# A change to a kernel

A Trainium2 kernel in Tile for eight cores. Each change is traced through the code before it is run; then its result is given, and at the end why.

## The inputs

From the reference program:

~~~python
D_MODEL = 1024
BATCH = 1
SEQ = 512
DEPTH = 2
N_EVEN = (DEPTH + 1) // 2
N_ODD = DEPTH // 2
A_HEADS = 8
A_HEAD_DIM = 64
IDX_HEADS = 4
IDX_DIM = 64
TOPK_MAX = 256
Q_BLOCK = 128
B_HEADS = 4
B_DK = 64
B_DV = 128
GLA_RANK = 16
GLA_TAU = 16.0
GLA_CHUNK = 64
C_WIDTH = D_MODEL
CONV_WIDTH = 31
REL_BUCKETS = 32
REL_MAX_EXACT = 16
REL_MAX_DIST = 128
EPS = 1e-6
A_W = A_HEADS * A_HEAD_DIM
B_KW = B_HEADS * B_DK
B_VW = B_HEADS * B_DV
EVEN_SPLIT = [A_W, A_W, A_W, A_W,
              IDX_HEADS * IDX_DIM, IDX_DIM, IDX_HEADS,
              B_KW, B_KW, B_VW, B_VW, GLA_RANK]
EVEN_COLS = int(sum(EVEN_SPLIT))
ODD_SPLIT = [C_WIDTH, C_WIDTH, C_WIDTH]
ODD_COLS = int(sum(ODD_SPLIT))
MIX_W = A_W + B_VW
kernel_name = "hybrid_dsa_gla_conformer_block"
_drawn_inputs = setup_float32
def setup_float32(seed: int = 0) -> dict:
    key = jax.random.key(0)
    ks = jax.random.split(key, 20)
    f32 = jnp.float32
    nrm = lambda k, shape, s: jax.random.normal(k, shape, f32) * s
    return {
        "x": nrm(ks[0], (BATCH, SEQ, D_MODEL), 1.0),
        "rel_bias": nrm(ks[1], (REL_BUCKETS, A_HEADS), 0.5),
        "norm_even": 1.0 + nrm(ks[2], (N_EVEN, D_MODEL), 0.02),
        "w_in_even": nrm(ks[3], (N_EVEN, D_MODEL, EVEN_COLS), D_MODEL ** -0.5),
        "w_gla_lr": nrm(ks[4], (N_EVEN, GLA_RANK, B_KW), GLA_RANK ** -0.5),
        "b_gla_lr": nrm(ks[5], (N_EVEN, B_KW), 0.1),
        "gla_norm": 1.0 + nrm(ks[6], (N_EVEN, B_DV), 0.02),
        "w_out_even": nrm(ks[7], (N_EVEN, MIX_W, D_MODEL), MIX_W ** -0.5),
        "norm_odd": 1.0 + nrm(ks[8], (N_ODD, D_MODEL), 0.02),
        "w_in_odd": nrm(ks[9], (N_ODD, D_MODEL, ODD_COLS), D_MODEL ** -0.5),
        "conv_w": nrm(ks[10], (N_ODD, CONV_WIDTH, C_WIDTH), CONV_WIDTH ** -0.5),
        "conv_b": nrm(ks[11], (N_ODD, C_WIDTH), 0.02),
        "conv_ln_g": 1.0 + nrm(ks[12], (N_ODD, C_WIDTH), 0.02),
        "conv_ln_b": nrm(ks[13], (N_ODD, C_WIDTH), 0.02),
        "w_out_odd": nrm(ks[14], (N_ODD, C_WIDTH, D_MODEL), C_WIDTH ** -0.5),
        "norm_f": 1.0 + nrm(ks[15], (D_MODEL,), 0.02),
    }
def setup_float32(seed=0):
    import zlib
    import numpy as np
    out = dict(_drawn_inputs(seed))
    spreads = {}
    factors = {'norm_even': 2.949,
     'b_gla_lr': 2.97,
     'gla_norm': 6.568,
     'norm_odd': 6.336,
     'conv_b': 4.409,
     'conv_ln_g': 7.643,
     'conv_ln_b': 8.0,
     'norm_f': 2.864}
    for name, (base, spread) in spreads.items():
        noise = np.random.default_rng([zlib.crc32(name.encode()), seed]).standard_normal(out[name].shape)
        drawn = base * np.exp(spread * noise) if base else spread * noise
        out[name] = __import__('jax').numpy.asarray(drawn.astype(out[name].dtype))
    for name, factor in factors.items():
        out[name] = (out[name] * factor).astype(out[name].dtype)
    return out
def setup_inputs():
    return {k: jnp.asarray(v).astype(jnp.bfloat16) for k, v in setup_float32(0).items()}
~~~

## The kernel

This version passes the check below.

~~~python
import math
from contextlib import ExitStack
import numpy as np
import ml_dtypes
from concourse import mybir
import concourse.bass as bass
from concourse.replica_groups import PhysicalAddress, get_dma_mask_from_physical, logical_to_physical_core_id
BF = mybir.dt.bfloat16
F32 = mybir.dt.float32
I16 = mybir.dt.int16
AF = mybir.ActivationFunctionType
OP = mybir.AluOpType
AX = mybir.AxisListType
ALL = ("core_a", "core_b", "hbm")
GRP = [list(range(8))]
EPS = 1e-6
NEG = -30000.0
def input_shard_spec():
    return {
        "x": (None, ALL, None),
        "conv_w": (None, None, ALL),
        "conv_b": (None, ALL),
    }
def _bucket(d):
    if d < 16:
        return d
    v = np.float32(np.log(np.float32(d) / np.float32(16))) / np.float32(math.log(8.0)) * np.float32(16)
    return min(16 + int(np.float32(v)), 31)
def _consts():
    cb = np.zeros((128, 343), np.float32)
    for j in range(2):
        cb[64 * j : 64 * j + 64, 0:64] = np.arange(64)[:, None] <= np.arange(64)[None, :]
    for hp in range(4):
        for j in range(2):
            for b in range(16):
                cb[32 * hp + 16 * j + b, 167 + 64 * j + 63 - b] = 1.0
    le = lambda t: -(np.arange(64)[:, None] <= np.asarray(t)[None, :]).astype(np.float32)
    t = np.arange(64)
    mid = np.array([15, 47])
    cb[:64, 64:128] = le(t) - le(mid[t // 32])
    cb[:64, 128:130] = le(mid)
    cb[:64, 130:132] = le([63, 63]) - le(mid)
    cb[:64, 132:134] = le([47, 47]) - le(mid)
    cb[:64, 134:135] = le([63])
    cb[:, 135:167] = np.tile(np.eye(32), (4, 1))
    oh = np.zeros((33, 1024), np.float32)
    for u in range(1024):
        d = 511 - u
        oh[32 if d < 0 else _bucket(d), u] = 1.0
    tab = np.zeros((8, 16), np.float32)
    for c in range(8):
        tab[c, :8] = np.arange(8) < c
        tab[c, 8] = 64 * c
        tab[c, 9] = 64 * c - 320
    b16 = lambda a: a.astype(ml_dtypes.bfloat16)
    return b16(cb), b16(oh), tab
def kernel(tc, ins, outs):
    nc = tc.nc
    V, S, G, T = nc.vector, nc.scalar, nc.gpsimd, nc.tensor
    out = outs[0]
    cb_np, oh_np, tab_np = _consts()
    cb_d = nc.inline_tensor(cb_np, name="kc_bf")
    oh_d = nc.inline_tensor(oh_np, name="kc_oh")
    tab_d = nc.inline_tensor(tab_np, name="kc_tab")
    rdram = nc.dram_tensor("relbias_tab", [8, 1024], BF)
    ET = mybir.EngineType
    def gated(inst, dep):
        tc.add_manual_dep(inst.ins, dep.name, mybir.DependencyInfo(mybir.DependencyClass.Sync, mybir.DependencyReason.DATA), reason="queue order")
    with tc.sbuf_pool(name="sb", bufs=1) as P, tc.sbuf_pool(name="sw", bufs=4) as PW, tc.psum_pool(name="psl", bufs=4) as PL, tc.psum_pool(
        name="psa", bufs=4
    ) as PA, tc.manual_schedule(engines={ET.PE, ET.SP, ET.Activation, ET.DVE, ET.Pool}), ExitStack() as es:
        TAGS = {"junk0": "jk", "junk1": "jk", "junk2": "jk"}
        for a, b in (
            ("xg", "thg"),
            ("xh", "tht"),
            ("rl0", "dc"),
            ("rl1", "dg_"),
            ("bias", "nn"),
            ("cp", "sc"),
            ("oh", "x1"),
            ("rsb", "pay"),
            ("xl", "hn1"),
            ("wgb", "vc"),
            ("az", "ln"),
            ("ez", "thl"),
            ("lz", "sl_"),
            ("nz", "xf"),
        ):
            TAGS[a] = TAGS[b] = "sh_" + a
        def st(shape, dt, name):
            if name in ("wk", "wv", "wq", "wqk", "wvb", "wga"):
                return PW.tile(shape, dt, name=name, tag="w8")
            return P.tile(shape, dt, name=name, tag=TAGS.get(name, name))
        def ps(shape, name, dt=F32):
            return PA.tile(shape, dt, name=name, tag="ps")
        def psl(shape, name, dt=F32):
            return PL.tile(shape, dt, name=name, tag="psl")
        kiA = st([64, 8, 64], F32, "kiA")
        kTA = st([128, 8, 256], BF, "kTA")
        vA = st([128, 4, 512], BF, "vA")
        kvA = st([128, 8, 260], BF, "kvA")
        h1x = [st([128, 8, 128], BF, f"h1{j}") for j in range(4)]
        rec = st([128, 8, 128], BF, "rec")
        y0 = st([128, 8, 256], BF, "y0")
        y1 = st([128, 8, 256], BF, "y1")
        for t in (y0, y1):
            G.memset(t[:], 0.0)
        RX = dict(kiA=kiA, kTA=kTA, vA=vA, kvA=kvA, rec=rec, y0=y0, y1=y1)
        RX.update({f"h1{j}": t for j, t in enumerate(h1x)})
        cc = es.enter_context(tc.collective(replica_groups=GRP, shared_outs=[t[:] for t in RX.values()], sems=len(RX)))
        SEM = dict(zip(RX, cc.sems))
        mhalf = st([128, 1], F32, "mhalf")
        V.memset(mhalf[:], -0.5)
        epsc = st([128, 1], F32, "epsc")
        V.memset(epsc[:], EPS)
        S.preload_act_table_set("natural_log_exp_and_others")
        x2 = st([128, 512], BF, "x2")
        nc.sync.dma_start(out=x2[0:64, :], in_=ins["x"][0, :, 0:512])
        S.dma_start(out=x2[64:128, :], in_=ins["x"][0, :, 512:1024])
        vecg = st([8, 128], BF, "vecg")
        S.dma_start(out=vecg[:], in_=ins["norm_even"][0].rearrange("(k p) -> k p", p=128))
        we = ins["w_in_even"][0].rearrange("(k p) n -> p k n", p=128)
        wkw = st([128, 8, 68], BF, "wkw")
        nc.sync.dma_start(out=wkw[:], in_=we[:, :, 2304:2372])
        wqi = st([128, 8, 256], BF, "wqi")
        nc.sync.dma_start(out=wqi[:], in_=we[:, :, 2048:2304])
        cb = st([128, 343], BF, "cb")
        S.dma_start(out=cb[:], in_=cb_d[:, :])
        wglr = st([17, 256], BF, "wglr")
        S.dma_start(out=wglr[0:16, :], in_=ins["w_gla_lr"][0])
        S.dma_start(out=wglr[16:17, :], in_=ins["b_gla_lr"][0:1, :])
        dif = st([128, 256], F32, "dif")
        G.iota(dif[:], [[1, 256]], base=0, channel_multiplier=-1, allow_small_or_imprecise_dtypes=True)
        tb = st([128, 256], F32, "tb")
        for u in range(2):
            sl = slice(64 * u, 64 * u + 64)
            G.iota(tb[sl, :], [[1, 256]], base=1 + 256 * u, channel_multiplier=0, allow_small_or_imprecise_dtypes=True)
        G.tensor_scalar(tb[:], tb[:], -(2.0 ** -110), None, OP.mult)
        idt = st([128, 128], BF, "idt")
        wz = st([128, 512], BF, "wz")
        V.memset(wz[:], 0.0)
        V.tensor_scalar(idt[:], dif[:, 0:128], 0.0, None, OP.is_equal)
        ident = idt[:]
        id32 = st([128, 128], F32, "id32")
        V.tensor_scalar(id32[:], dif[:, 0:128], 0.0, None, OP.is_equal)
        pairm = st([128, 2, 64], F32, "pairm")
        V.tensor_tensor(
            pairm[:], id32[:, 0:64].unsqueeze(1).to_broadcast([128, 2, 64]), id32[:, 64:128].unsqueeze(1).to_broadcast([128, 2, 64]), OP.add
        )
        ones32 = st([64, 128], F32, "ones32")
        V.memset(ones32[:], 1.0)
        def spin(n, name):
            p_ = ps([128, 512], "spin" + name)
            for i in range(n):
                T.matmul(p_[:], lhsT=wz[:, 0:128], rhs=wz[:], start=True, stop=True)
        spin(6, "0")
        pid = nc.sync.partition_id()
        tab = st([128, 16], F32, "tab")
        nc.sync.dma_start(out=tab[:], in_=tab_d[bass.ds(pid, 1), :].to_broadcast([128, 16]))
        relb = st([33, 8], BF, "relb")
        V.memset(relb[32:33, :], NEG)
        G.dma_start(out=relb[0:32, :], in_=ins["rel_bias"][:, :])
        oh = st([33, 1024], BF, "oh")
        G.dma_start(out=oh[:], in_=oh_d[:, :])
        i2 = st([128, 2, 2, 64], BF, "i2")
        i2l = i2[:, 0].rearrange("p a c -> p (a c)")
        i2u = i2[:, 1].rearrange("p a c -> p (a c)")
        tri = cb[:, 0:64]
        rev = cb[:, 167:343]
        cum = cb[0:64, 64:135]
        ones_k = st([128, 128], BF, "ones_k")
        V.memset(ones_k[:], 1.0 / 1024.0)
        def rms_scale(ss, name):
            pt = ps([128, 1], name + "_ps")
            T.matmul(pt[:], lhsT=pairm[:].rearrange("p a t -> p (a t)"), rhs=ss[:], start=True, stop=True)
            ms = st([128, 1], F32, name + "_ms")
            V.tensor_scalar(ms[:], pt[:], 1.0 / 1024.0, EPS, OP.mult, OP.add)
            r = st([128, 1], F32, name + "_r")
            G.tensor_tensor(r[:], ms[:], mhalf[:], OP.pow)
            return r
        def col_bcast(col, n, name):
            d = st([n, n], F32, name + "_d")
            V.tensor_scalar(d[:], id32[0:n, 0:n], col, None, OP.mult)
            pt = ps([128, n], name + "_p")
            T.matmul(pt[:], lhsT=ones32[0:n, :], rhs=d[:], start=True, stop=True)
            return pt
        def gcol(v, base):
            return v[:, base : base + 8].rearrange("p (nh j) -> p j nh", nh=2).unsqueeze(3).to_broadcast([128, 4, 2, 64])
        junk0 = st([128, 512], BF, "junk0")
        ss0 = st([128, 1], F32, "ss0")
        S.activation(junk0[:], x2[:], AF.Square, accum_out=ss0[:])
        pt0 = ps([128, 4, 128], "pt0", BF)
        for j in range(4):
            T.transpose(pt0[:, j, :], x2[:, 128 * j : 128 * j + 128], ident)
        spin(1, "z")
        pv = ps([128, 8], "pv", BF)
        T.transpose(pv[:], vecg[:], ident[0:8, 0:8])
        vg = st([128, 8], F32, "vg")
        V.tensor_copy(vg[:], pv[:])
        xg = st([128, 4, 2, 64], F32, "xg")
        V.tensor_tensor(xg[:], pt0[:].rearrange("p j (nh t) -> p j nh t", nh=2), gcol(vg, 0), OP.mult)
        r0 = rms_scale(ss0, "r0")
        spin(3, "a")
        xh = st([128, 4, 2, 64], BF, "xh")
        S.copy(xh[:], xg[:])
        xl = st([128, 4, 2, 64], BF, "xl")
        V.tensor_tensor(xl[:], xg[:], xh[:], OP.subtract)
        pr0 = col_bcast(r0[0:64, :], 64, "r0b")
        rbc = st([128, 64], F32, "rbc")
        S.copy(rbc[:], pr0[:])
        def hk(k):
            return hT[:, k % 4, k // 4, :]
        def proj_T(dst_ps, w, c0, m):
            for k in range(8):
                T.matmul(dst_ps, lhsT=w[:, k, c0 : c0 + m], rhs=hk(k), start=(k == 0), stop=(k == 7))
        def xparts():
            for a, xt in enumerate((xh, xl)):
                for k in range(8):
                    yield a * 8 + k, k, xt[:, k % 4, k // 4, :]
        pki = ps([64, 64], "pki")
        for i, k, xk in xparts():
            T.matmul(pki[:], lhsT=wkw[:, k, 0:64], rhs=xk, start=(i == 0), stop=(i == 15))
        kiT = st([64, 64], F32, "kiT")
        t_ki = V.tensor_tensor(kiT[:], pki[:], rbc[0:64, :], OP.mult).ins
        cc.remote_dma_broadcast_einops(kiA[:], kiT[:], remote_sem=SEM["kiA"], repeat="R p f -> S p R f")
        cc.wait_inc(SEM["kiA"], 16, acquire=[kiA[:]])
        hT = st([128, 4, 2, 64], BF, "hT")
        G.tensor_tensor(
            hT[:].rearrange("p j n t -> p (j n) t"), xg[:].rearrange("p j n t -> p (j n) t"), rbc[:].unsqueeze(1).to_broadcast([128, 8, 64]), OP.mult
        )
        cp = st([128, 256], F32, "cp")
        for u in range(2):
            sl = slice(64 * u, 64 * u + 64)
            V.tensor_scalar(cp[sl, :], dif[sl, :], tab[sl, 8 + u : 9 + u], -1.0e30, OP.is_gt, OP.mult)
        V.tensor_tensor(cp[:], cp[:], tb[:], OP.add)
        pqi = ps([64, 4, 64], "pqi")
        for h in range(4):
            for i, k, xk in xparts():
                T.matmul(pqi[:, h, :], lhsT=wqi[:, k, 64 * h : 64 * h + 64], rhs=xk, start=(i == 0), stop=(i == 15))
        qiT = st([64, 4, 64], F32, "qiT")
        S.copy(qiT[:], pqi[:])
        pw = ps([128, 4], "pw")
        for j in range(2):
            for i, k, xk in xparts():
                T.matmul(pw[64 * j : 64 * j + 64, :], lhsT=xk, rhs=wkw[:, k, 64:68], start=(i == 0), stop=(i == 15))
        wcol = st([128, 4], F32, "wcol")
        V.tensor_copy(wcol[:], pw[:])
        wd = st([128, 2, 64], F32, "wd")
        for pr in range(2):
            for j in range(2):
                sl = slice(64 * j, 64 * j + 64)
                V.tensor_scalar(wd[sl, pr, :], ident[sl, 64 * j : 64 * j + 64], wcol[sl, 2 * pr + j : 2 * pr + j + 1], None, OP.mult)
        def wload(name, c0, dep=None):
            w = st([128, 8, 512], BF, name)
            d = nc.sync.dma_start(out=w[:], in_=we[:, :, c0 : c0 + 512])
            if dep is not None:
                gated(d, dep)
            return w
        wgb = st([128, 8, 528], BF, "wgb")
        nc.sync.dma_start(out=wgb[:], in_=we[:, :, 3396:3924])
        wqk = st([128, 8, 512], BF, "wqk")
        nc.sync.dma_start(out=wqk[:, 0:1], in_=we[:, 0:1, 2372:2884])
        gated(nc.sync.dma_start(out=wqk[:, 1:8], in_=we[:, 1:8, 2372:2884]), t_ki)
        wvb = wload("wvb", 2884)
        wk = wload("wk", 512)
        kif = kiA[:].rearrange("p r t -> p (r t)")
        cum32 = st([64, 71], F32, "cum32")
        G.tensor_copy(cum32[:], cum)
        G.memset(i2[:], 0.0)
        for j in range(2):
            sl = slice(64 * j, 64 * j + 64)
            G.tensor_copy(i2[sl, j], ident[sl, sl].unsqueeze(1).to_broadcast([64, 2, 64]))
        lrT = st([17, 64], BF, "lrT")
        G.memset(lrT[:], 1.0)
        sf = [st([128, 2, 16], F32, f"sf{i}") for i in range(4)]
        for t in sf:
            G.memset(t[:], 0.0)
        plr = ps([16, 64], "plr")
        proj_T(plr[:], wgb, 512, 16)
        S.copy(lrT[0:16, :], plr[:])
        pz = ps([64, 256], "pz")
        rl, psc = [], []
        for pr in range(2):
            pc_ = ps([128, 512], f"psc{pr}")
            T.matmul(pc_[:], lhsT=qiT[:, 2 * pr : 2 * pr + 2, :].rearrange("p h t -> p (h t)"), rhs=kif, start=True, stop=True)
            r = st([128, 512], F32, f"rl{pr}")
            if pr == 0:
                S.activation(r[:], pc_[:], AF.Relu)
            else:
                V.tensor_scalar(r[:], pc_[:], 0.0, None, OP.max)
            rl.append(r)
        T.matmul(pz[:], lhsT=lrT[:], rhs=wglr[:], start=True, stop=True)
        pscore = ps([128, 256], "pscore")
        for pr in range(2):
            for u in range(2):
                T.matmul(
                    pscore[64 * u : 64 * u + 64, :],
                    lhsT=wd[:, pr, :],
                    rhs=rl[pr][:, 256 * u : 256 * u + 256],
                    start=(pr == 0),
                    stop=(pr == 1),
                    skip_group_check=True,
                )
            if pr == 0:
                T.matmul(pscore[:], lhsT=id32[:], rhs=cp[:], start=False, stop=False, skip_group_check=True)
        vec = st([57, 128], BF, "vec")
        G.dma_start(out=vec[0:8, :], in_=ins["norm_odd"][0].rearrange("(k p) -> k p", p=128))
        G.dma_start(out=vec[8:16, :], in_=ins["conv_ln_g"][0].rearrange("(k p) -> k p", p=128))
        G.dma_start(out=vec[16:24, :], in_=ins["conv_ln_b"][0].rearrange("(k p) -> k p", p=128))
        G.dma_start(out=vec[24:25, :], in_=ins["gla_norm"][0:1, :])
        G.dma_start(out=vec[25:26, :], in_=ins["conv_b"][0:1, :])
        G.dma_start(out=vec[26:57, :], in_=ins["conv_w"][0])
        az = st([64, 256], F32, "az")
        S.activation(az[:], pz[:], AF.Abs)
        ez = st([64, 256], F32, "ez")
        S.activation(ez[:], az[:], AF.Exp, scale=-1.0)
        nz = st([64, 256], F32, "nz")
        S.activation(nz[:], pz[:], AF.Relu, scale=-1.0)
        lz = st([64, 256], F32, "lz")
        S.activation(lz[:], ez[:], AF.Ln, bias=1.0)
        work = st([128, 256], F32, "work")
        sc = st([128, 256], F32, "sc")
        srt = st([128, 16, 8], F32, "srt")
        for b in range(16):
            srct = pscore if b == 0 else work
            V.max(srt[:, b, :], srct[:])
            if b < 15:
                V.match_replace(out=work[:], in_to_replace=srt[:, b, :], in_values=srct[:], imm_value=-3.0e38)
            if b == 0:
                S.copy(sc[:], pscore[:])
        srf = srt[:].rearrange("p b e -> p (b e)")
        swp = st([128, 128], F32, "swp")
        V.tensor_copy(swp[0:64, :], srf[64:128, ::-1])
        V.tensor_copy(swp[64:128, :], srf[0:64, ::-1])
        top = st([128, 128], F32, "top")
        V.tensor_tensor(top[:], srf, swp[:], OP.max)
        thr = st([128, 1], F32, "thr")
        V.tensor_reduce(thr[:], top[:], AX.X, OP.min)
        pen = st([128, 256], BF, "pen")
        V.tensor_scalar(pen[:], sc[:], thr[:], NEG, OP.is_lt, OP.mult)
        rsb = st([8, 1024], BF, "rsb")
        for n2 in range(2):
            pr8 = ps([8, 512], f"pr8{n2}")
            T.matmul(pr8[:], lhsT=relb[:], rhs=oh[:, 512 * n2 : 512 * n2 + 512], start=True, stop=True)
            S.copy(rsb[:, 512 * n2 : 512 * n2 + 512], pr8[:])
        wq = wload("wq", 0)
        nc.sync.dma_start(out=rdram[:, :], in_=rsb[:])
        wv = wload("wv", 1024)
        bias = st([128, 560], BF, "bias")
        nc.sync.dma_start(out=bias[:], in_=bass.AP(rdram, pid * (-64) + 448, [[1024, 8], [1, 16], [1, 560]]))
        pbc = ps([128, 2, 71], "pbc")
        for hp in range(2):
            for z, zt in enumerate((nz, lz)):
                T.matmul(pbc[:, hp, :], lhsT=zt[:, 128 * hp : 128 * hp + 128], rhs=cum32[:], start=(z == 0), stop=(z == 1))
        dm = st([128, 2, 64], F32, "dm")
        S.copy(dm[:], pbc[:, :, 0:64])
        dmk = st([128, 2, 64], F32, "dmk")
        G.tensor_scalar(dmk[:], dm[:], -640.0, None, OP.max)
        dmq = st([128, 2, 64], F32, "dmq")
        fex = st([128, 3, 2, 2], F32, "fex")
        S.activation(fex[:].rearrange("p i a s -> p a i s"), pbc[:, :, 64:70].rearrange("p a (i s) -> p a i s", i=3), AF.Exp, scale=1.0 / 16)
        bl = st([128, 2], F32, "bl")
        S.copy(bl[:], pbc[:, :, 70])
        pqk = ps([128, 4, 64], "pqk")
        for i in (2, 3, 0, 1):
            proj_T(pqk[:, i, :], wqk, 128 * i, 128)
        qkb = st([128, 4, 64], F32, "qkb")
        S.copy(qkb[:, 2:4], pqk[:, 2:4])
        e2 = st([128, 2, 2, 32], F32, "e2")
        fl = lambda t: t[:].rearrange("p a s t -> p (a s t)")
        S.activation(fl(e2), dmk[:].rearrange("p a t -> p (a t)"), AF.Exp, scale=-1.0 / 16)
        S.mul(qkb[:, 0:2], pqk[:, 0:2], 0.125)
        pvb = ps([128, 512], "pvb")
        for k in range(8):
            for j in range(2):
                T.matmul(pvb[64 * j : 64 * j + 64, :], lhsT=hk(k), rhs=wvb[:, k, :], start=(k == 0), stop=(k == 7))
        vb = st([128, 512], BF, "vb")
        S.copy(vb[:], pvb[:])
        q1 = st([128, 2, 2, 32], BF, "q1")
        k1 = st([128, 2, 2, 32], BF, "k1")
        G.tensor_tensor(fl(k1), qkb[:, 2:4].rearrange("p a t -> p (a t)"), fl(e2), OP.mult)
        q2 = st([128, 2, 2, 32], BF, "q2")
        k2 = st([128, 2, 2, 32], BF, "k2")
        kB = st([128, 2, 2, 32], BF, "kB")
        def fbc(i):
            return fex[:, i].unsqueeze(3).to_broadcast([128, 2, 2, 32])
        G.tensor_tensor(k2[:], k1[:], fbc(1), OP.mult)
        pgb = ps([128, 256], "pgb")
        for k in range(8):
            for hp in range(2):
                T.matmul(pgb[64 * hp : 64 * hp + 64, :], lhsT=hk(k), rhs=wgb[:, k, 256 * hp : 256 * hp + 256], start=(k == 0), stop=(k == 7))
        pkt = ps([64, 2, 128], "pkt", BF)
        for hp in range(2):
            T.transpose(pkt[:, hp, :], k2[:, hp].rearrange("p s t -> p (s t)"), ident)
        kk = st([64, 2, 128], BF, "kk")
        S.copy(kk[:], pkt[:])
        pkv = ps([128, 2, 128], "pkv")
        for hp in range(2):
            for j in range(2):
                h = 2 * hp + j
                T.matmul(pkv[64 * j : 64 * j + 64, hp, :], lhsT=kk[:, hp, 64 * j : 64 * j + 64], rhs=vb[0:64, 128 * h : 128 * h + 128], start=True, stop=True)
        kvs = st([128, 260], BF, "kvs")
        G.tensor_copy(kvs[:, 256:258], bl[:])
        G.tensor_tensor(kvs[:, 258:260], bl[:], kvs[:, 256:258], OP.subtract)
        G.tensor_scalar(dmq[:], dm[:], 640.0, None, OP.min)
        t_kv = S.copy(kvs[:, 0:256], pkv[:].rearrange("p a e -> p (a e)")).ins
        cc.remote_dma_broadcast_einops(kvA[:], kvs[:], remote_sem=SEM["kvA"], repeat="R p f -> S p R f")
        cc.wait_inc(SEM["kvA"], 16, acquire=[kvA[:]])
        e1 = st([128, 2, 2, 32], F32, "e1")
        S.activation(fl(e1), dmq[:].rearrange("p a t -> p (a t)"), AF.Exp, scale=1.0 / 16)
        S.preload_act_table_set("exp_and_others")
        pk = ps([128, 4, 64], "pk")
        for hp in range(4):
            proj_T(pk[:, hp, :], wk, 128 * hp, 128)
        kT = st([128, 4, 64], BF, "kT")
        t_k = S.copy(kT[:], pk[:]).ins
        cc.remote_dma_broadcast_einops(kTA[:], kT[:].rearrange("p h t -> p (h t)"), remote_sem=SEM["kTA"], repeat="R p f -> S p R f")
        cc.wait_inc(SEM["kTA"], 16, acquire=[kTA[:]])
        pvt = ps([128, 57], "pvt", BF)
        T.transpose(pvt[:], vec[:], ident[0:57, 0:57])
        vt = st([128, 57], F32, "vt")
        S.copy(vt[:], pvt[:])
        gn2 = st([128, 1], F32, "gn2")
        G.tensor_scalar(gn2[:], vt[:, 24:25], 0.5, None, OP.mult)
        wga = wload("wga", 1536, t_k)
        woe = st([128, 8, 1024], BF, "woe")
        def load_woe(kq):
            return nc.sync.dma_start(
                out=woe[:, 2 * kq : 2 * kq + 2], in_=ins["w_out_even"][0, 256 * kq : 256 * kq + 256].rearrange("(k p) n -> p k n", p=128)
            )
        load_woe(2)
        load_woe(3)
        G.tensor_tensor(fl(q1), qkb[:, 0:2].rearrange("p a t -> p (a t)"), fl(e1), OP.mult)
        G.tensor_tensor(kB[:], k1[:], fbc(2), OP.mult)
        G.tensor_tensor(q2[:], q1[:], fbc(0), OP.mult)
        thb = st([128, 256], F32, "thb")
        S.activation(thb[:], pgb[:], AF.Tanh, scale=0.5)
        gbs = st([128, 256], F32, "gbs")
        S.copy(gbs[:], pgb[:])
        gb1 = st([128, 256], F32, "gb1")
        S.activation(gb1[:], thb[:], AF.Identity, bias=1.0)
        spin(2, "k")
        pq = ps([128, 4, 64], "pq")
        for hp in range(4):
            proj_T(pq[:, hp, :], wq, 128 * hp, 128)
        qT = st([128, 4, 64], BF, "qT")
        S.mul(qT[:], pq[:], 0.125)
        lg = [psl([128, 512], f"lg{hp}") for hp in range(4)]
        for a in range(4):
            for hp in range(4):
                sl = slice(32 * hp, 32 * hp + 32)
                T.matmul(
                    lg[hp][:], lhsT=rev[sl, 16 * a : 16 * a + 128], rhs=bias[sl, 16 * a : 16 * a + 512], start=(a == 0), stop=False, skip_group_check=True
                )
        pat = ps([128, 2, 64], "pat")
        for hp in range(2):
            for j in range(2):
                sl = slice(64 * j, 64 * j + 64)
                T.matmul(pat[sl, hp, 0:32], lhsT=k1[sl, hp].rearrange("p s t -> p (s t)"), rhs=q1[sl, hp, 0, :], start=True, stop=True)
                T.matmul(pat[sl, hp, 32:64], lhsT=kB[sl, hp].rearrange("p s t -> p (s t)"), rhs=q1[sl, hp, 1, :], start=True, stop=True)
        at = st([128, 2, 64], BF, "at")
        at0 = st([128, 2, 64], BF, "at0")
        S.copy(at0[:], pat[:])
        G.tensor_tensor(at[:], at0[:], tri.unsqueeze(1).to_broadcast([128, 2, 64]), OP.mult)
        mskb = tab[:, 0:8].unsqueeze(1).to_broadcast([128, 2, 8])
        bla = st([128, 2, 8], F32, "bla")
        kvt = kvA[:, :, 256:260].rearrange("p m (i a) -> p i a m", i=2)
        G.tensor_tensor(bla[:], kvt[:, 0], kvt[:, 1], OP.add)
        G.tensor_tensor(sf[0][:, :, 0:7], bla[:, :, 1:8], mskb[:, :, 1:8], OP.mult)
        for i, d in enumerate((1, 2, 4)):
            G.tensor_tensor(sf[i + 1][:, :, 0:8], sf[i][:, :, 0:8], sf[i][:, :, d : d + 8], OP.add)
        wex = st([128, 2, 8], F32, "wex")
        S.activation(wex[:], sf[3][:, :, 0:8], AF.Exp, scale=1.0 / 16)
        wm = st([128, 8, 2], F32, "wm")
        G.tensor_tensor(wm[:].rearrange("p m a -> p a m"), wex[:], mskb, OP.mult)
        qw = st([128, 8, 2, 64], BF, "qw")
        G.tensor_tensor(
            qw[:],
            q2[:].rearrange("p a s t -> p a (s t)").unsqueeze(1).to_broadcast([128, 8, 2, 64]),
            wm[:].unsqueeze(3).to_broadcast([128, 8, 2, 64]),
            OP.mult,
        )
        wc2 = st([128, 31], F32, "wc2")
        dgw = st([128, 31, 32], BF, "dgw")
        upad = st([128, 30 + 512], BF, "upad")
        gb2 = st([128, 256], F32, "gb2")
        G.tensor_tensor(gb2[:], gb1[:], gbs[:], OP.mult)
        for hp in range(4):
            for j in range(2):
                sl = slice(64 * j, 64 * j + 64)
                T.matmul(
                    lg[hp][sl, :],
                    lhsT=qT[sl, hp, :],
                    rhs=kTA[sl, :, 64 * hp : 64 * hp + 64],
                    start=False,
                    stop=False,
                    skip_group_check=True,
                )
        for hp in range(4):
            T.matmul(lg[hp][:, 0:256], lhsT=i2l, rhs=pen[:], start=False, stop=False, skip_group_check=True)
            T.matmul(lg[hp][:, 256:512], lhsT=i2u, rhs=pen[:], start=False, stop=True, skip_group_check=True)
        sm = st([128, 4], F32, "sm")
        p, mxs = [], []
        for hp in range(4):
            mx = st([128, 1], F32, f"mx{hp}")
            V.tensor_reduce(mx[:], lg[hp][:], AX.X, OP.max, negate=True)
            mxs.append(mx)
            p.append(st([128, 4, 8, 16], BF, f"p{hp}"))
        def att_exp(hp):
            S.activation(p[hp][:], lg[hp][:].rearrange("p (r q s) -> p q r s", r=8, q=4), AF.Exp, bias=mxs[hp][:], accum_out=sm[:, hp : hp + 1])
        att_exp(0)
        att_exp(1)
        pvv = ps([128, 256], "pvv")
        for k in range(8):
            for nh in range(2):
                T.matmul(pvv[64 * nh : 64 * nh + 64, :], lhsT=hk(k), rhs=wv[:, k, 256 * nh : 256 * nh + 256], start=(k == 0), stop=(k == 7))
        vo = st([64, 512], BF, "vo")
        S.copy(vo[:, 0:256], pvv[0:64, :])
        t_v = S.copy(vo[:, 256:512], pvv[64:128, :]).ins
        cc.remote_dma_broadcast_einops(vA[:], vo[:], remote_sem=SEM["vA"], repeat="R (q p) f -> S (R p) q f", sizes={"q": 4, "p": 16})
        cc.wait_inc(SEM["vA"], 16, acquire=[vA[:]])
        pobs = [ps([128, 128], f"pob{j}") for j in range(2)]
        for m in range(-1, 8):
            for h in range(4):
                hp, j = h // 2, h % 2
                sl = slice(64 * j, 64 * j + 64)
                po_ = pobs[j][64 * hp : 64 * hp + 64, :]
                if m < 0:
                    T.matmul(po_, lhsT=at[sl, hp, :], rhs=vb[sl, 128 * h : 128 * h + 128], start=True, stop=False)
                else:
                    T.matmul(po_, lhsT=qw[sl, m, hp, :], rhs=kvA[sl, m, 128 * hp : 128 * hp + 128], start=False, stop=(m == 7))
        sso = st([128, 2], F32, "sso")
        jo = st([128, 128], BF, "jo")
        for j in range(2):
            S.activation(jo[:], pobs[j][:], AF.Square, accum_out=sso[:, j : j + 1])
        mso = st([128, 2], F32, "mso")
        G.tensor_scalar(mso[:], sso[:], 1.0 / 128.0, EPS, OP.mult, OP.add)
        rso = st([128, 2], F32, "rso")
        G.tensor_tensor(rso[:], mso[:], mhalf[:].to_broadcast([128, 2]), OP.pow)
        mix = st([128, 8, 64], BF, "mix")
        att_exp(2)
        att_exp(3)
        obn = st([128, 256], BF, "obn")
        for j in range(2):
            S.mul(obn[:, 128 * j : 128 * j + 128], pobs[j][:], rso[:, j : j + 1])
        ob = st([128, 256], BF, "ob")
        G.tensor_tensor(ob[:], gb2[:], obn[:], OP.mult)
        G.memset(upad[:, 0:30], 0.0)
        G.tensor_scalar(wc2[:], vt[:, 26:57], 0.5, None, OP.mult)
        G.tensor_tensor(
            dgw[:], cb[:, 135:167].unsqueeze(1).to_broadcast([128, 31, 32]), wc2[:].unsqueeze(2).to_broadcast([128, 31, 32]), OP.mult
        )
        for kq in (0, 1):
            gated(load_woe(kq), t_v)
        wodd = st([128, 3, 8, 128], BF, "wodd")
        wo_src = ins["w_in_odd"][0].rearrange("(k p) n -> p k n", p=128)
        for g3 in range(3):
            nc.sync.dma_start(out=wodd[:, g3], in_=wo_src[:, :, bass.ds(pid * 128 + g3 * 1024, 128)])
        nf = st([128, 512], BF, "nf")
        for nh in range(2):
            nc.sync.dma_start(
                out=nf[64 * nh : 64 * nh + 64, :],
                in_=ins["norm_f"][nh * 512 : nh * 512 + 512].unsqueeze(0).to_broadcast([64, 512]),
            )
        pga = ps([128, 4, 64], "pga")
        for hp in range(4):
            proj_T(pga[:, hp, :], wga, 128 * hp, 128)
        tha = st([128, 4, 64], F32, "tha")
        S.activation(tha[:], pga[:], AF.Tanh, scale=0.5)
        pT = st([128, 4, 4, 128], BF, "pT")
        poa = ps([128, 4, 64], "poa")
        ptp, drs = [], []
        for hp in range(4):
            rs = st([128, 1], F32, f"rs{hp}")
            V.reciprocal(rs[:], sm[:, hp : hp + 1])
            dr = st([128, 128], BF, f"dr{hp}")
            V.tensor_scalar(dr[:], ident, rs[:], None, OP.mult)
            drs.append(dr)
        spin(3, "m")
        for hp in range(4):
            pt_ = psl([128, 4, 128], f"ptp{hp}")
            for q in range(4):
                T.matmul(pt_[:, q, :], lhsT=p[hp][:, q].rearrange("p r s -> p (r s)"), rhs=drs[hp][:], start=True, stop=True)
            (S.copy if hp % 2 else V.tensor_copy)(pT[:, hp], pt_[:])
        pmb = ps([128, 2, 128], "pmb", BF)
        for j in range(2):
            T.transpose(pmb[:, j, :], ob[:, 128 * j : 128 * j + 128], ident)
        S.mul(mix[:, 4:8, :].rearrange("p (a j) t -> p j a t", a=2), pmb[:].rearrange("p j (a t) -> p j a t", a=2), gn2[:])
        sga = st([128, 4, 64], F32, "sga")
        V.scalar_tensor_tensor(
            sga[:].rearrange("p h t -> p (h t)"), tha[:].rearrange("p h t -> p (h t)"), 1.0, pga[:].rearrange("p h t -> p (h t)"), OP.add, OP.mult
        )
        px1 = ps([128, 512], "px1")
        def out0(ks):
            for k in ks:
                for nh in range(2):
                    T.matmul(
                        px1[64 * nh : 64 * nh + 64, :], lhsT=mix[:, k, :], rhs=woe[:, k, 512 * nh : 512 * nh + 512], start=(k == 4), stop=(k == 3)
                    )
        for hp in range(4):
            for j in range(2):
                h = 2 * hp + j
                for q in range(4):
                    T.matmul(
                        poa[64 * j : 64 * j + 64, hp, :],
                        lhsT=vA[:, q, 64 * h : 64 * h + 64],
                        rhs=pT[:, hp, q, 64 * j : 64 * j + 64],
                        start=(q == 0),
                        stop=(q == 3),
                    )
        V.scalar_tensor_tensor(mix[:, 0:4, :], poa[:], 0.5, sga[:], OP.mult, OP.mult)
        out0(range(4, 8))
        out0(range(0, 4))
        S.preload_act_table_set("natural_log_exp_and_others")
        def rms_ln(ss, name):
            pt = ps([128, 1], name + "_ps")
            for a in range(2):
                T.matmul(pt[:], lhsT=pairm[:].rearrange("p a t -> p (a t)"), rhs=ss[:, a : a + 1], start=(a == 0), stop=(a == 1))
            l = st([128, 1], F32, name + "_l")
            S.activation(l[:], pt[:], AF.Ln, scale=1.0 / 1024.0, bias=epsc[:])
            r = st([128, 1], F32, name + "_r")
            S.activation(r[:], l[:], AF.Exp, scale=-0.5)
            return r
        x1 = st([128, 512], F32, "x1")
        ss1 = st([128, 2], F32, "ss1")
        junk1 = st([128, 512], BF, "junk1")
        hs = [slice(0, 256), slice(256, 512)]
        for a in range(2):
            V.tensor_tensor(x1[:, hs[a]], px1[:, hs[a]], x2[:, hs[a]], OP.add)
            S.activation(junk1[:, hs[a]], x1[:, hs[a]], AF.Square, accum_out=ss1[:, a : a + 1])
        hn1 = st([128, 512], BF, "hn1")
        V.tensor_copy(hn1[:], x1[:])
        r1 = rms_ln(ss1, "r1")
        S.preload_act_table_set("exp_and_others")
        dr1 = st([128, 128], BF, "dr1")
        V.tensor_scalar(dr1[:], ident, r1[:], None, OP.mult)
        pt1 = ps([128, 4, 128], "pt1")
        h1 = st([128, 4, 2, 64], BF, "h1")
        for j in range(4):
            T.matmul(pt1[:, j, :], lhsT=hn1[:, 128 * j : 128 * j + 128], rhs=dr1[:], start=True, stop=True)
        for j in range(4):
            t_h1 = V.tensor_tensor(
                h1[:, j],
                pt1[:, j].rearrange("p (nh t) -> p nh t", nh=2),
                vt[:, 0:8].rearrange("p (nh j) -> p j nh", nh=2)[:, j].unsqueeze(2).to_broadcast([128, 2, 64]),
                OP.mult,
            ).ins
            cc.remote_dma_broadcast_einops(
                h1x[j][:], h1[:, j].rearrange("p n t -> p (n t)"), remote_sem=SEM[f"h1{j}"], repeat="R p f -> S p R f"
            )
        for j in range(4):
            cc.wait_inc(SEM[f"h1{j}"], 16, acquire=[h1x[j][:]])
        woo = st([128, 8, 1024], BF, "woo")
        d = nc.sync.dma_start(out=woo[:], in_=ins["w_out_odd"][0].rearrange("(k p) n -> p k n", p=128))
        gated(d, t_h1)
        spin(8, "2")
        pp = [psl([128, 512], f"pp{g3}") for g3 in range(3)]
        for ja in ((0,), (1,), (2, 3)):
            for g3 in (1, 0, 2):
                for j in ja:
                    for nh in range(2):
                        T.matmul(
                            pp[g3][:],
                            lhsT=wodd[:, g3, 4 * nh + j, :],
                            rhs=h1x[j][:, :, 64 * nh : 64 * nh + 64],
                            start=(j == 0 and nh == 0),
                            stop=(j == 3 and nh == 1),
                        )
        thg = st([128, 512], F32, "thg")
        tht = st([128, 512], F32, "tht")
        pay = st([128, 8, 2, 64], BF, "pay")
        for a in range(2):
            S.activation(thg[:, hs[a]], pp[1][:, hs[a]], AF.Tanh, scale=0.5)
            V.scalar_tensor_tensor(upad[:, 30 + 256 * a : 286 + 256 * a], thg[:, hs[a]], 1.0, pp[0][:, hs[a]], OP.add, OP.mult)
        S.activation(tht[:], pp[2][:], AF.Tanh, scale=0.5)
        pc = [ps([128, 512], f"pc{g}") for g in range(4)]
        vc = st([128, 4, 512], BF, "vc")
        for i in range(31):
            for g in range(4):
                j = i % 4
                T.matmul(
                    pc[g][32 * j : 32 * j + 32, :],
                    lhsT=dgw[32 * g : 32 * g + 32, i, :],
                    rhs=upad[32 * g : 32 * g + 32, i : i + 512],
                    start=(i < 4),
                    stop=(i + 4 > 30),
                    skip_group_check=True,
                )
        V.scalar_tensor_tensor(
            pay[:, :, 1, :], tht[:].rearrange("p (r t) -> p r t", r=8), 1.0, pp[2][:].rearrange("p (r t) -> p r t", r=8), OP.add, OP.mult
        )
        py = [psl([128, 256], f"py{a}") for a in range(2)]
        for a in range(2):
            for g in range(4):
                (V.tensor_copy if g % 2 else S.copy)(vc[:, g, hs[a]], pc[g][:, hs[a]])
            for g in range(4):
                T.matmul(py[a][32 * g : 32 * g + 32, :], lhsT=cb[:, 135:167], rhs=vc[:, g, hs[a]], start=True, stop=True, skip_group_check=True)
        S.activation(pay[:, 0:4, 0, :], py[0][:].rearrange("p (r t) -> p r t", r=4), AF.Identity, bias=vt[:, 25:26])
        V.tensor_scalar(pay[:, 4:8, 0, :], py[1][:].rearrange("p (r t) -> p r t", r=4), vt[:, 25:26], None, OP.add)
        S.preload_act_table_set("natural_log_exp_and_others")
        cc.remote_dma_broadcast_einops(rec[:], pay[:].rearrange("p r a t -> p r (a t)"), remote_sem=SEM["rec"], rearrange="R p S f -> S p R f")
        cc.wait_inc(SEM["rec"], 16, acquire=[rec[:]])
        spin(9, "3")
        pmu = ps([128, 64], "pmu")
        for k in range(8):
            T.matmul(pmu[:], lhsT=ones_k[:], rhs=rec[:, k, 0:64], start=(k == 0), stop=(k == 7))
        spin(4, "4")
        ks = [slice(0, 4), slice(4, 8)]
        def bch(t):
            return t.unsqueeze(1).to_broadcast([128, 4, 64])
        def bcc(c0, a):
            return vt[:, c0 + 4 * a : c0 + 4 * a + 4].unsqueeze(2).to_broadcast([128, 4, 64])
        dc = st([128, 8, 64], F32, "dc")
        dsq = st([128, 8, 64], BF, "dsq")
        pva = ps([128, 64], "pva")
        for a in range(2):
            V.tensor_tensor(dc[:, ks[a]], rec[:, ks[a], 0:64], bch(pmu[:]), OP.subtract)
            S.activation(dsq[:, ks[a]], dc[:, ks[a]], AF.Square)
        for k in range(8):
            T.matmul(pva[:], lhsT=ones_k[:], rhs=dsq[:, k, :], start=(k == 0), stop=(k == 7))
        lv = st([128, 64], F32, "lv")
        S.activation(lv[:], pva[:], AF.Ln, bias=epsc[:])
        rv = st([128, 64], F32, "rv")
        S.activation(rv[:], lv[:], AF.Exp, scale=-0.5)
        S.preload_act_table_set("exp_and_others")
        spin(7, "5")
        dg_ = st([128, 8, 64], F32, "dg_")
        nn = st([128, 8, 64], F32, "nn")
        ln = st([128, 8, 64], F32, "ln")
        thl = st([128, 8, 64], F32, "thl")
        sl_ = st([128, 8, 64], F32, "sl_")
        f = st([128, 8, 64], BF, "f")
        for a in range(2):
            V.tensor_tensor(dg_[:, ks[a]], dc[:, ks[a]], bcc(8, a), OP.mult)
        pcs = [slice(0, 2), slice(2, 5), slice(5, 8)]
        def pb(t, kk):
            return t.unsqueeze(1).to_broadcast([128, kk.stop - kk.start, 64])
        def ln_piece(kk):
            V.tensor_tensor(nn[:, kk], dg_[:, kk], pb(rv[:], kk), OP.mult)
            V.tensor_tensor(ln[:, kk], nn[:, kk], vt[:, 16 + kk.start : 16 + kk.stop].unsqueeze(2).to_broadcast([128, kk.stop - kk.start, 64]), OP.add)
            S.activation(thl[:, kk], ln[:, kk], AF.Tanh, scale=0.5)
            G.tensor_tensor(sl_[:, kk], ln[:, kk], rec[:, kk, 64:128], OP.mult)
        def f_piece(kk):
            V.scalar_tensor_tensor(f[:, kk], thl[:, kk], 1.0, sl_[:, kk], OP.add, OP.mult)
        ln_piece(pcs[0])
        ln_piece(pcs[1])
        f_piece(pcs[0])
        ln_piece(pcs[2])
        f_piece(pcs[1])
        f_piece(pcs[2])
        S.preload_act_table_set("natural_log_exp_and_others")
        px2 = ps([128, 512], "px2")
        for k in range(8):
            for nh in range(2):
                T.matmul(px2[64 * nh : 64 * nh + 64, :], lhsT=f[:, k, :], rhs=woo[:, k, 512 * nh : 512 * nh + 512], start=(k == 0), stop=(k == 7))
        xf = st([128, 512], F32, "xf")
        ss2 = st([128, 2], F32, "ss2")
        junk2 = st([128, 512], BF, "junk2")
        for a in range(2):
            V.scalar_tensor_tensor(xf[:, hs[a]], px2[:, hs[a]], 0.25, x1[:, hs[a]], OP.mult, OP.add)
            S.activation(junk2[:, hs[a]], xf[:, hs[a]], AF.Square, accum_out=ss2[:, a : a + 1])
        r2 = rms_ln(ss2, "r2")
        yo = st([128, 512], BF, "yo")
        for a in range(2):
            V.scalar_tensor_tensor(yo[:, hs[a]], xf[:, hs[a]], r2[:], nf[:, hs[a]], OP.mult, OP.mult)
        for arm in tc.SwitchCoreId([ET.Pool], n=512):
            rank = arm.logical % 8
            node = arm.pa.node_id
            phys = [logical_to_physical_core_id(arm.logical - rank + r, node, trn_type="TRN2") for r in range(8)]
            masks = [get_dma_mask_from_physical(p_, phys[0]) for p_ in phys]
            to = PhysicalAddress.from_phys(phys[0])
            for a, yr in enumerate((y0, y1)):
                cc.remote_dma(
                    yr[:, rank, :], yo[:, hs[a]], remote_sem=SEM[f"y{a}"], pid=to.pnc, routing_id=to.rid, dma_engine_mask=masks[rank]
                )
            if rank == 0:
                for a, yr in enumerate((y0, y1)):
                    cc.wait_inc(SEM[f"y{a}"], sum(m.bit_count() for m in masks), acquire=[yr[:]])
        ov = out[0].rearrange("(r t) (n a c) -> n a t r c", r=8, n=2, a=2)
        for a, yr in enumerate((y0, y1)):
            for nh in range(2):
                (nc.sync if nh == 0 else S).dma_start(out=ov[nh, a], in_=yr[64 * nh : 64 * nh + 64])
~~~

## The check

Each version is built for the chip and then run in the instruction-level simulator with its race detector on. The run must end, and the outputs must be finite and agree with the reference within bounds. A version can fail by a data race, a semaphore race, a deadlock, NaN or inf, wrong values, a read of memory that it has not written, or a refusal by the build. The simulator fills memory that was never written with NaN and refuses most reads of bytes that still belong to an earlier tile. Tile gives a tile its slot at its first write; tiles of one tag take their slots in the order in which the code first writes them, while other ready work may be reordered; a deadlock over slots is found when the kernel is built.

## Change 1, to the kernel above

~~~diff
--- before.py
+++ after.py
@@ -4,7 +4,6 @@
 import ml_dtypes
 from concourse import mybir
 import concourse.bass as bass
-from concourse.replica_groups import PhysicalAddress, get_dma_mask_from_physical, logical_to_physical_core_id
 BF = mybir.dt.bfloat16
 F32 = mybir.dt.float32
 I16 = mybir.dt.int16
@@ -100,12 +99,11 @@
         vA = st([128, 4, 512], BF, "vA")
         kvA = st([128, 8, 260], BF, "kvA")
         h1x = [st([128, 8, 128], BF, f"h1{j}") for j in range(4)]
+        rA = st([128, 8, 64], F32, "rA")
         rec = st([128, 8, 128], BF, "rec")
         y0 = st([128, 8, 256], BF, "y0")
         y1 = st([128, 8, 256], BF, "y1")
-        for t in (y0, y1):
-            G.memset(t[:], 0.0)
-        RX = dict(kiA=kiA, kTA=kTA, vA=vA, kvA=kvA, rec=rec, y0=y0, y1=y1)
+        RX = dict(kiA=kiA, kTA=kTA, vA=vA, kvA=kvA, rA=rA, rec=rec, y0=y0, y1=y1)
         RX.update({f"h1{j}": t for j, t in enumerate(h1x)})
         cc = es.enter_context(tc.collective(replica_groups=GRP, shared_outs=[t[:] for t in RX.values()], sems=len(RX)))
         SEM = dict(zip(RX, cc.sems))
@@ -622,32 +620,36 @@
             S.activation(r[:], l[:], AF.Exp, scale=-0.5)
             return r
         x1 = st([128, 512], F32, "x1")
+        hn1 = st([128, 512], BF, "hn1")
         ss1 = st([128, 2], F32, "ss1")
         junk1 = st([128, 512], BF, "junk1")
         hs = [slice(0, 256), slice(256, 512)]
+        pt1 = ps([128, 4, 128], "pt1", BF)
+        h1 = st([128, 4, 2, 64], BF, "h1")
+        for a in range(2):
+            V.tensor_tensor(hn1[:, hs[a]], px1[:, hs[a]], x2[:, hs[a]], OP.add)
+        for j in range(4):
+            T.transpose(pt1[:, j, :], hn1[:, 128 * j : 128 * j + 128], ident)
         for a in range(2):
             V.tensor_tensor(x1[:, hs[a]], px1[:, hs[a]], x2[:, hs[a]], OP.add)
             S.activation(junk1[:, hs[a]], x1[:, hs[a]], AF.Square, accum_out=ss1[:, a : a + 1])
-        hn1 = st([128, 512], BF, "hn1")
-        V.tensor_copy(hn1[:], x1[:])
+            for j in (2 * a, 2 * a + 1):
+                t_h1 = V.tensor_tensor(
+                    h1[:, j],
+                    pt1[:, j].rearrange("p (nh t) -> p nh t", nh=2),
+                    vt[:, 0:8].rearrange("p (nh j) -> p j nh", nh=2)[:, j].unsqueeze(2).to_broadcast([128, 2, 64]),
+                    OP.mult,
+                ).ins
+                cc.remote_dma_broadcast_einops(
+                    h1x[j][:], h1[:, j].rearrange("p n t -> p (n t)"), remote_sem=SEM[f"h1{j}"], repeat="R p f -> S p R f"
+                )
         r1 = rms_ln(ss1, "r1")
         S.preload_act_table_set("exp_and_others")
-        dr1 = st([128, 128], BF, "dr1")
-        V.tensor_scalar(dr1[:], ident, r1[:], None, OP.mult)
-        pt1 = ps([128, 4, 128], "pt1")
-        h1 = st([128, 4, 2, 64], BF, "h1")
-        for j in range(4):
-            T.matmul(pt1[:, j, :], lhsT=hn1[:, 128 * j : 128 * j + 128], rhs=dr1[:], start=True, stop=True)
-        for j in range(4):
-            t_h1 = V.tensor_tensor(
-                h1[:, j],
-                pt1[:, j].rearrange("p (nh t) -> p nh t", nh=2),
-                vt[:, 0:8].rearrange("p (nh j) -> p j nh", nh=2)[:, j].unsqueeze(2).to_broadcast([128, 2, 64]),
-                OP.mult,
-            ).ins
-            cc.remote_dma_broadcast_einops(
-                h1x[j][:], h1[:, j].rearrange("p n t -> p (n t)"), remote_sem=SEM[f"h1{j}"], repeat="R p f -> S p R f"
-            )
+        pr1 = col_bcast(r1[0:64, :], 64, "r1b")
+        rb1 = st([128, 64], F32, "rb1")
+        S.copy(rb1[:], pr1[:])
+        cc.remote_dma_broadcast_einops(rA[:], rb1[:], remote_sem=SEM["rA"], repeat="R p f -> S p R f")
+        cc.wait_inc(SEM["rA"], 16, acquire=[rA[:]])
         for j in range(4):
             cc.wait_inc(SEM[f"h1{j}"], 16, acquire=[h1x[j][:]])
         woo = st([128, 8, 1024], BF, "woo")
@@ -669,10 +671,18 @@
         thg = st([128, 512], F32, "thg")
         tht = st([128, 512], F32, "tht")
         pay = st([128, 8, 2, 64], BF, "pay")
-        for a in range(2):
-            S.activation(thg[:, hs[a]], pp[1][:, hs[a]], AF.Tanh, scale=0.5)
-            V.scalar_tensor_tensor(upad[:, 30 + 256 * a : 286 + 256 * a], thg[:, hs[a]], 1.0, pp[0][:, hs[a]], OP.add, OP.mult)
-        S.activation(tht[:], pp[2][:], AF.Tanh, scale=0.5)
+        rf = rA[:].rearrange("p r t -> p (r t)")
+        pr_ = st([128, 512], F32, "pr_")
+        for a in range(2):
+            V.tensor_tensor(pr_[:, hs[a]], pp[1][:, hs[a]], rf[:, hs[a]], OP.mult)
+            S.activation(thg[:, hs[a]], pr_[:, hs[a]], AF.Tanh, scale=0.5)
+        for a in range(2):
+            V.scalar_tensor_tensor(thg[:, hs[a]], thg[:, hs[a]], 1.0, rf[:, hs[a]], OP.add, OP.mult)
+        for a in range(2):
+            V.tensor_tensor(upad[:, 30 + 256 * a : 286 + 256 * a], thg[:, hs[a]], pp[0][:, hs[a]], OP.mult)
+        pg_ = st([128, 512], F32, "pg_")
+        V.tensor_tensor(pg_[:], pp[2][:], rf, OP.mult)
+        S.activation(tht[:], pg_[:], AF.Tanh, scale=0.5)
         pc = [ps([128, 512], f"pc{g}") for g in range(4)]
         vc = st([128, 4, 512], BF, "vc")
         for i in range(31):
@@ -687,7 +697,7 @@
                     skip_group_check=True,
                 )
         V.scalar_tensor_tensor(
-            pay[:, :, 1, :], tht[:].rearrange("p (r t) -> p r t", r=8), 1.0, pp[2][:].rearrange("p (r t) -> p r t", r=8), OP.add, OP.mult
+            pay[:, :, 1, :], tht[:].rearrange("p (r t) -> p r t", r=8), 1.0, pg_[:].rearrange("p (r t) -> p r t", r=8), OP.add, OP.mult
         )
         py = [psl([128, 256], f"py{a}") for a in range(2)]
         for a in range(2):
@@ -761,22 +771,12 @@
             S.activation(junk2[:, hs[a]], xf[:, hs[a]], AF.Square, accum_out=ss2[:, a : a + 1])
         r2 = rms_ln(ss2, "r2")
         yo = st([128, 512], BF, "yo")
-        for a in range(2):
+        for a, yr in enumerate((y0, y1)):
             V.scalar_tensor_tensor(yo[:, hs[a]], xf[:, hs[a]], r2[:], nf[:, hs[a]], OP.mult, OP.mult)
-        for arm in tc.SwitchCoreId([ET.Pool], n=512):
-            rank = arm.logical % 8
-            node = arm.pa.node_id
-            phys = [logical_to_physical_core_id(arm.logical - rank + r, node, trn_type="TRN2") for r in range(8)]
-            masks = [get_dma_mask_from_physical(p_, phys[0]) for p_ in phys]
-            to = PhysicalAddress.from_phys(phys[0])
-            for a, yr in enumerate((y0, y1)):
-                cc.remote_dma(
-                    yr[:, rank, :], yo[:, hs[a]], remote_sem=SEM[f"y{a}"], pid=to.pnc, routing_id=to.rid, dma_engine_mask=masks[rank]
-                )
-            if rank == 0:
-                for a, yr in enumerate((y0, y1)):
-                    cc.wait_inc(SEM[f"y{a}"], sum(m.bit_count() for m in masks), acquire=[yr[:]])
+            cc.remote_dma_broadcast_einops(yr[:], yo[:, hs[a]], remote_sem=SEM[f"y{a}"], repeat="R p f -> S p R f")
         ov = out[0].rearrange("(r t) (n a c) -> n a t r c", r=8, n=2, a=2)
+        for a, yr in enumerate((y0, y1)):
+            cc.wait_inc(SEM[f"y{a}"], 16, acquire=[yr[:]])
         for a, yr in enumerate((y0, y1)):
             for nh in range(2):
                 (nc.sync if nh == 0 else S).dma_start(out=ov[nh, a], in_=yr[64 * nh : 64 * nh + 64])
~~~

### Trace

1. The diff, in order.
 - Import: the three routing names go.
 - Receivers: `rA` [128,8,64] F32 joins `RX`, with one more semaphore. The memsets of `y0`, `y1` go.
 - Norm 1: `hn1` now comes directly from `px1 + x2`. `pt1` becomes BF16 and is filled by transposes. `h1` is sent without `r1`. `r1` is broadcast to `rb1` and sent into `rA`. `dr1` goes.
 - Gates: `pr_` and `pg_` ([128,512] F32) hold projections scaled by `rf`; `upad`, `tht` and `pay` follow.
 - Tail: the gather to rank 0 becomes a broadcast into `y0`, `y1` on every core, with a wait of 16 each.

2. Imports and names. The removed names occurred only in the deleted `SwitchCoreId` block. `RX` grows from 11 entries to 12, and `sems=len(RX)` with `dict(zip(RX, cc.sems))` keeps key and semaphore aligned: `rA` is fifth, `y0` and `y1` are seventh and eighth, the `h1` ones follow. Each key has one sender call and one wait. No semaphore serves two phases, so no other increment can satisfy a wait.

3. Does removing the memsets leave bytes of `y0` unwritten? Before, only rank 0 received, yet every core ran `dma_start(out=ov[nh, a], in_=yr[...])`, so the other cores needed the zeros. Now `cc.remote_dma_broadcast_einops(yr[:], yo[:, hs[a]], ..., repeat="R p f -> S p R f")` fills [128,8,256] from eight senders of [128,256]. Senders 0, 3 and 7 fill `yr[:, 0]`, `yr[:, 3]` and `yr[:, 7]`, so all 8 x 256 columns are covered. The wait of 16 with `acquire=[yr[:]]` precedes the output DMA. The shapes match the `kTA` broadcast. Both halves of `yo` are written before their sends and never rewritten. The bytes are supplied.

4. Could the remote write arrive before the receiver is ready for it? `y0`, `y1` and `rA` have tags of their own and no local writer now, so there is no earlier tile or memset to overrun. They are in `shared_outs`, as `kiA` is.

5. Normalisation algebra. Before, `h1 = x1 * r1 * g`. Now `h1 = bf16(x1) * g`, and each projection gets `r1` per token. Matmul columns are `h1x[j][:, :, 64*nh : 64*nh+64]`, i.e. column 64r+t for core r, token t. `rf` flattens `rA` as "p r t -> p (r t)": column 0 is core 0 token 0, column 200 is core 3 token 8, column 511 is core 7 token 63. These agree, and the token scale commutes with the contraction over features.

6. Is `rb1` indexed by token on every partition? `pairm` adds both halves, so `r1[0:64]` is the full-row scale for tokens 0..63. `col_bcast` builds diag(r1) in [64,64] and multiplies with `ones32[0:64, :]` as lhsT [64,128], giving [128,64] with column t equal to r1[t]. `S.copy(rb1[:], pr1[:])` evacuates it. `r1b_d`, `r1b_p` and `rb1` are new names. The scale is right.

7. Gate values. `pr_ = pp[1]*r`, `thg = tanh(0.5*pr_)`, then `thg = (thg+1)*r`, and `upad = thg*pp[0]`, equal to the former (tanh+1) times normalised pp0, with one factor r. `wc2` still carries the 0.5. `pg_ = pp[2]*r` feeds both `tht` and `pay`, so that gate also has one r. The writes `30:286` and `286:542` cover all 512 live columns; columns 0:30 are still zeroed earlier.

8. Operand legality. Each new VectorE instruction takes at most one PSUM tensor: `px1` with `x2`, `pp[1]` with `rf`, `pp[0]` with `thg`, `pp[2]` with `rf`, `pt1` with `vt`. The Trainium skill says two PSUM inputs would read the second as zeros; none has two. The in-place `thg` update keeps output and input at identical addresses, with a second tensor input, so no split-port overlap arises. GpSimd receives no PSUM operand.

9. BF16 transposes into `pt1`. Each `pt1[:, j, :]` has 128 two-byte elements at byte offset 256j, four slices using 1024 bytes of one bank. The Trainium skill says 2-byte transposes write aligned pairs correctly with unit step and even runs on 4-byte starts, and never accumulate. All four satisfy this. Clearing written bits leaves neighbouring slices' data intact. VectorE reads of `pt1` depend on the transposes, and the following PE writes go to another tile's bank, so a bank collision has no opening.

10. Can the queues or slots block? PE order: `out0`, four transposes, two norm matmuls, the `col_bcast` matmul, `spin2`, then `pp`. VectorE order: both `hn1` halves, x1 half 0, h1 0 and 1, x1 half 1, h1 2 and 3, then `r1b_d`. ScalarE squares each x1 half, then runs Ln and Exp. The norm matmul needs both squares, and those need `px1`, already finished, and, through the VectorE order, the transposes, which precede it on PE. In tag `ps`, `px1`, `pt1`, `r1_ps`, `r1b_p` are four tiles; `spin2` follows and needs the oldest, `px1`, whose last reader is x1 half 1, which awaits no later PE work. `pt1` needs a slot before `r1_ps`; the slots it can take belong to `pga`, `pmb` or `poa`, whose readers precede `out0`. No cycle forms.

11. Cross-core order. All four `h1` sends and the `rA` send precede the first wait, `cc.wait_inc(SEM["rA"], 16, ...)`. Hence no core withholds a payload another core needs. `pp` reads are ordered by the h1 acquires, and `rf` by the `rA` acquire. The sources `h1` and `rb1` have no later writer. `hn1` shares a slot with `xl`, whose index projections are long consumed; `hn1` is still second in that tag. `x1` shares only with `oh`.

12. Space, bytes per partition. Receivers 34880, `w8` 32768, constants and early inputs 13382, shared tags 34048, the index and attention front 7632, the middle with `woe` 42136, and the last part with `wodd`, `woo`, `pr_`, `pg_`, `rb1`, `r1b_d` about 40000. The total is near 204850, against about 208 KiB. The margin is about 8 KB, and rounding of a few dozen small tiles to 32 bytes takes about 1 KB. The growth of roughly 6.5 KB fits.

13. Numerics and tables. `bf16(x1)` was formed before as well. Now `h1` is rounded without r1, which changes magnitude but not relative rounding; `rf` stays F32. `rms_ln` runs under the log/exp set, and Tanh after `preload_act_table_set("exp_and_others")`. The mean square plus EPS stays positive, so no NaN source appears.

14. Weighing. No certain or possible fault was reached. The riskiest new access is VectorE reading `rA` after eight remote writes; `cc.wait_inc(SEM["rA"], 16, acquire=[rA[:]])` closes it. The unzeroed `y0`, `y1` are closed by the full broadcast and its waits. The forecast is a pass; the residual doubt is the allocator's exact reserve.

Verdict before the run: it passes the check (chance of passing: 88 in 100).

### Result

The version passed the check.

## Why change 1 passed

A near version read memory that it had not written, or went out of bounds:

~~~text
concourse.bass_interp.WorkerFailure: Worker process crashed during simulation: 2 (exit code 1), 3 (exit code 1), 4 (exit code 1), 5 (exit code 1), 6 (exit code 1), 7 (exit code 1), 8 (exit code 1)
Worker 2 raised RuntimeError: Attempt to read data for sbuf tensor y0_117 (id: 15) accessed memory that's uninitialized
(The other workers' errors are in this exception's `raised`, and on stderr.)
~~~

From that version to this one (the hunks that bear on the fault; 4 others are left out):

~~~diff
--- before.py
+++ after.py
@@ -101,10 +100,9 @@
         kvA = st([128, 8, 260], BF, "kvA")
         h1x = [st([128, 8, 128], BF, f"h1{j}") for j in range(4)]
+        rA = st([128, 8, 64], F32, "rA")
         rec = st([128, 8, 128], BF, "rec")
         y0 = st([128, 8, 256], BF, "y0")
         y1 = st([128, 8, 256], BF, "y1")
-        for t in ():
-            G.memset(t[:], 0.0)
-        RX = dict(kiA=kiA, kTA=kTA, vA=vA, kvA=kvA, rec=rec, y0=y0, y1=y1)
+        RX = dict(kiA=kiA, kTA=kTA, vA=vA, kvA=kvA, rA=rA, rec=rec, y0=y0, y1=y1)
         RX.update({f"h1{j}": t for j, t in enumerate(h1x)})
         cc = es.enter_context(tc.collective(replica_groups=GRP, shared_outs=[t[:] for t in RX.values()], sems=len(RX)))
@@ -762,20 +772,10 @@
         r2 = rms_ln(ss2, "r2")
         yo = st([128, 512], BF, "yo")
-        for a in range(2):
+        for a, yr in enumerate((y0, y1)):
             V.scalar_tensor_tensor(yo[:, hs[a]], xf[:, hs[a]], r2[:], nf[:, hs[a]], OP.mult, OP.mult)
-        for arm in tc.SwitchCoreId([ET.Pool], n=512):
-            rank = arm.logical % 8
-            node = arm.pa.node_id
-            phys = [logical_to_physical_core_id(arm.logical - rank + r, node, trn_type="TRN2") for r in range(8)]
-            masks = [get_dma_mask_from_physical(p_, phys[0]) for p_ in phys]
-            to = PhysicalAddress.from_phys(phys[0])
-            for a, yr in enumerate((y0, y1)):
-                cc.remote_dma(
-                    yr[:, rank, :], yo[:, hs[a]], remote_sem=SEM[f"y{a}"], pid=to.pnc, routing_id=to.rid, dma_engine_mask=masks[rank]
-                )
-            if rank == 0:
-                for a, yr in enumerate((y0, y1)):
-                    cc.wait_inc(SEM[f"y{a}"], sum(m.bit_count() for m in masks), acquire=[yr[:]])
+            cc.remote_dma_broadcast_einops(yr[:], yo[:, hs[a]], remote_sem=SEM[f"y{a}"], repeat="R p f -> S p R f")
         ov = out[0].rearrange("(r t) (n a c) -> n a t r c", r=8, n=2, a=2)
+        for a, yr in enumerate((y0, y1)):
+            cc.wait_inc(SEM[f"y{a}"], 16, acquire=[yr[:]])
         for a, yr in enumerate((y0, y1)):
             for nh in range(2):
~~~

The easiest place to break was the output read of `y0` and `y1`. Every core runs `dma_start(out=ov[nh, a], in_=yr[64 * nh : 64 * nh + 64])`, and the change deletes the `G.memset(t[:], 0.0)` loop.

The near version shows what that costs. It emptied the loop to `for t in ():` but kept the `tc.SwitchCoreId` block, whose `cc.remote_dma` sends go only to `phys[0]` and whose `wait_inc` stands under `if rank == 0:`. Only rank 0 received rows. Workers 2 to 8 crashed and worker 1 is not listed; the one printed text, worker 2's, is a read of uninitialized `y0`. Before, the memset supplied those bytes on the other seven cores. The rule, from the check and the message, is that the simulator refuses most reads of bytes that were never written or that still belong to an earlier tile.

Here `cc.remote_dma_broadcast_einops(yr[:], yo[:, hs[a]], ..., repeat="R p f -> S p R f")` pushes eight [128, 256] pieces into [128, 8, 256] on every core, so no column is left out. A `repeat=` push adds 2 per sender, 16 in all, and `cc.wait_inc(SEM[f"y{a}"], 16, acquire=[yr[:]])` makes the later output read wait for them.

The other new risk, the token scale, holds: `rf` column 64r+t is core r, token t, matching the `h1x` columns, and `acquire=[rA[:]]` orders its reads.

On a chip. No chip run of this version is shown, and a pass in the simulator leaves that open.

The trace in hindsight. The forecast was right, and step 3 decided it: it names the zeros the other cores needed and the broadcast that now replaces them. Steps 5 to 7 close the moved scale, and step 12's totals recount to about 204850 bytes.

Step 10 is false in one detail: "the slots it can take belong to `pga`, `pmb` or `poa`". `spinm` also carries tag `ps` and is first written between `pga` and `pmb`, so the four tiles before `px1` are `pga`, `spinm`, `pmb`, `poa`. It has no reader, so the conclusion stands.

The pass settles the open doubt in step 14 about the allocator's reserve: the build found room.

To carry over. When a change removes the zero fill of a receive buffer that every core reads, check that the new transfer writes all its bytes on every core, not only on one rank, and that a wait with that buffer in `acquire=` precedes the read.
